# A change to a kernel

A Trainium2 kernel in Tile. Each change is traced through the code before it is run; then its result is given, and at the end why.

## The inputs

From the reference program:

~~~python
D_MODEL = 1024
BATCH = 1
SEQ = 1024
DEPTH = 2
GRID_W = 64
CTX_LEN = 256
N_MIXERS = 4
EPS = 1e-6
ROPE_THETA = 10000.0
Q_BLOCK = 128
FNET_GROUPS = 8
FNET_GROUP_DIM = D_MODEL // FNET_GROUPS
DIFF_HEAD_DIM = 64
DIFF_HEADS = D_MODEL // (2 * DIFF_HEAD_DIM)
HGRN_EXPAND = 128
HGRN_HEADS = D_MODEL // HGRN_EXPAND
HGRN_HEAD_V = D_MODEL // HGRN_HEADS
HGRN_FORGET_DIM = HGRN_HEADS * HGRN_EXPAND
HGRN_CHUNK = 64
GQA_HEAD_DIM = 128
GQA_Q_HEADS = D_MODEL // GQA_HEAD_DIM
GQA_KV_HEADS = 2
GQA_GROUP = GQA_Q_HEADS // GQA_KV_HEADS
D_FF = -(-8 * D_MODEL // (3 * 256)) * 256
N_FNET_LAYERS = len(range(0, DEPTH, N_MIXERS))
N_DIFF_LAYERS = len(range(1, DEPTH, N_MIXERS))
N_HGRN_LAYERS = len(range(2, DEPTH, N_MIXERS))
N_GQA_LAYERS = len(range(3, DEPTH, N_MIXERS))
kernel_name = 'hybrid_interleaved_dit_trunk'
_drawn_inputs = setup_inputs
def setup_inputs(seed: int = 0) -> dict:
    key = jax.random.key(seed)
    ks = iter(jax.random.split(key, 32))
    D = D_MODEL
    def nrm(shape, scale):
        return jax.random.normal(next(ks), shape, jnp.float32) * scale
    def gain(shape):
        return 1.0 + nrm(shape, 0.05)
    return {
        'x': nrm((BATCH, SEQ, D), 1.0),
        'c': nrm((BATCH, D), 1.0),
        'ctx': nrm((BATCH, CTX_LEN, D), 1.0),
        'c_ctx': nrm((D,), 1.0),
        'w_ada': nrm((DEPTH, D, 6 * D), 0.5 * D ** -0.5),
        'b_ada': nrm((DEPTH, 6 * D), 0.02),
        'norm_gain': gain((DEPTH, 2, D)),
        'ffn_w_in': nrm((DEPTH, D, 2 * D_FF), D ** -0.5),
        'ffn_w_out': nrm((DEPTH, D_FF, D), D_FF ** -0.5),
        'fnet_w_out': nrm((N_FNET_LAYERS, D, D), D ** -0.5),
        'fnet_b_out': nrm((N_FNET_LAYERS, D), 0.02),
        'diff_w_in': nrm((N_DIFF_LAYERS, D, 3 * D), D ** -0.5),
        'diff_q_gain': gain((N_DIFF_LAYERS, 2, DIFF_HEAD_DIM)),
        'diff_k_gain': gain((N_DIFF_LAYERS, 2, DIFF_HEAD_DIM)),
        'diff_lambda': nrm((N_DIFF_LAYERS, 4, DIFF_HEAD_DIM), 0.1),
        'diff_subln_gain': gain((N_DIFF_LAYERS, 2 * DIFF_HEAD_DIM)),
        'diff_w_out': nrm((N_DIFF_LAYERS, D, D), D ** -0.5),
        'hgrn_w_in': nrm((N_HGRN_LAYERS, D, 5 * D), D ** -0.5),
        'hgrn_lower_bound': nrm((2, DEPTH, HGRN_FORGET_DIM), 1.0),
        'hgrn_norm_gain': gain((N_HGRN_LAYERS, HGRN_HEAD_V)),
        'hgrn_w_out': nrm((N_HGRN_LAYERS, D, D), D ** -0.5),
        'gqa_w_in': nrm((N_GQA_LAYERS, D, (GQA_Q_HEADS + 2 * GQA_KV_HEADS) * GQA_HEAD_DIM), D ** -0.5),
        'gqa_q_gain': gain((N_GQA_LAYERS, GQA_HEAD_DIM)),
        'gqa_k_gain': gain((N_GQA_LAYERS, GQA_HEAD_DIM)),
        'gqa_w_out': nrm((N_GQA_LAYERS, D, D), D ** -0.5),
    }
def setup_inputs(seed=0):
    import zlib
    import numpy as np
    out = dict(_drawn_inputs(seed))
    spreads = {}
    factors = {'fnet_b_out': 8.0,
     'diff_q_gain': 8.0,
     'diff_k_gain': 8.0,
     'diff_lambda': 4.231,
     'diff_subln_gain': 5.649}
    for name, (base, spread) in spreads.items():
        noise = np.random.default_rng([zlib.crc32(name.encode()), seed]).standard_normal(out[name].shape)
        drawn = base * np.exp(spread * noise) if base else spread * noise
        out[name] = __import__('jax').numpy.asarray(drawn.astype(out[name].dtype))
    for name, factor in factors.items():
        out[name] = (out[name] * factor).astype(out[name].dtype)
    return out
~~~

## The kernel

This version passes the check below. Parts that the changes do not touch are left out, as marked.

~~~python
import math
from contextlib import ExitStack
import numpy as np
import concourse.bass as bass
import concourse.tile as tile
from concourse import mybir
from concourse.masks import make_identity
F32 = mybir.dt.float32
F32R = mybir.dt.float32r
BF16 = mybir.dt.bfloat16
I32 = mybir.dt.int32
AF = mybir.ActivationFunctionType
ALU = mybir.AluOpType
AX = mybir.AxisListType
PSUM = bass.MemoryType.PSUM
DRAM = bass.MemoryType.DRAM
P = 128
D = 1024
NC = D // P
L = 1024
LC = 256
T = L + LC
# ... lines 23 to 28 left out
TGS = [(0, 512, 0), (512, 512, 0), (1024, 256, 1)]
def trunk(tc, a, dbg=None, stop=99):
    nc = tc.nc
    V, S, G, PE = nc.vector, nc.scalar, nc.gpsimd, nc.tensor
    es = ExitStack()
    cst = es.enter_context(tc.tile_pool(name="cst", bufs=1))
    dram = es.enter_context(tc.tile_pool(name="scratch", bufs=1, space=DRAM))
    def r32(ap):
        return ap.bitcast(F32)
    def mm3(out, wh, wl, mh, ml, start, stop):
        PE.matmul(out, wh, mh, start=start, stop=False)
        PE.matmul(out, wh, ml, start=False, stop=False)
        PE.matmul(out, wl, mh, start=False, stop=stop)
    def split(hl, src, lo_eng=None):
        S.activation(out=hl[:, 0], in_=src, func=AF.Copy)
        (lo_eng or V).tensor_tensor(out=hl[:, 1], in0=src, in1=r32(hl[:, 0]), op=ALU.subtract)
    def rsqrt_ops(y, v, t, steps=3):
        yi = y.bitcast(I32)
        V.tensor_scalar(yi, v.bitcast(I32), 1, None, op0=ALU.logical_shift_right)
        yield
        V.tensor_scalar(yi, yi, -1, 0x5F3759DF, op0=ALU.mult, op1=ALU.add)
        yield
        for _ in range(steps):
            V.tensor_tensor(out=t, in0=y, in1=y, op=ALU.mult)
            yield
            V.scalar_tensor_tensor(out=t, in0=t, scalar=-0.5, in1=v, op0=ALU.mult, op1=ALU.mult)
            yield
            V.scalar_tensor_tensor(out=y, in0=t, scalar=1.5, in1=y, op0=ALU.add, op1=ALU.mult)
            yield
    def run(*gens):
        gens = list(gens)
        while gens:
            for g in list(gens):
                try:
                    next(g)
# ... lines 64 to 67 left out
    pend = []
    def later(n, fn):
        pend.append([n, fn])
    def tick(n=1):
        for _ in range(n):
            due = []
            for p in pend:
                p[0] -= 1
                if p[0] <= 0:
                    due.append(p)
            for p in due:
                pend.remove(p)
                p[1]()
    def flush():
        while pend:
            tick()
    ident = cst.tile([P, P], F32, name="ident")
    make_identity(nc, ident)
    identr = cst.tile([P, P], F32R, name="identr")
    V.tensor_copy(identr, ident)
    ones = cst.tile([P, P], F32, name="ones")
    V.memset(ones, 1.0)
    main = ExitStack()
    ps = main.enter_context(tc.tile_pool(name="ps", bufs=8, space=PSUM, reuse_waits="tile"))
    wp = main.enter_context(tc.tile_pool(name="wp", bufs=8))
    sp = main.enter_context(tc.tile_pool(name="sp", bufs=4))
    up = main.enter_context(tc.tile_pool(name="up", bufs=1))
    turn = [0]
    def unit(k, dtype=F32R):
        return up.tile([P, 2, 512], dtype, name=f"un{k}", bufs=1)
    def bank():
# ... lines 99 to 105 stand in the diff
    def u2():
        return up.tile([P, 2, 256], F32R, name="u2", bufs=10)
    def s2():
        return sp.tile([P, 512], F32, name="s2", bufs=4)
    def whl():
        return wp.tile([P, 2, 512], F32R, name="whl", bufs=8)
    def wbig(name):
        return wp.tile([P, 1024], F32, name=name, tag="whl", bufs=8)
    def wload(src, lo_eng=None):
        raw = wp.tile([P, 512], F32, name="raw", bufs=3)
        if len(src.shape) == 3:
            nc.sync.dma_start(raw.rearrange("p (a b) -> p a b", a=src.shape[1]), src)
# ... lines 118 to 120 left out
        split(w, raw, lo_eng)
# ... lines 122 to 125 left out
    fm = ph1.enter_context(tc.tile_pool(name="fm", bufs=1, side="right"))
    mo = fm.tile([P, 2, 4, 512], F32R, name="mo")
    me = fm.tile([P, 2, 2, 512], F32R, name="me")
    mc = fm.tile([P, 2, 2, 256], F32R, name="mc")
    cs = cst.tile([P, 2, P], F32, name="cs")
    PAIRS = (0, 2, 1, 3)
    xs_ = {}
    for n, i in enumerate(PAIRS):
# ... lines 134 to 136 left out
        G.dma_start(mo[:, :, i], a["dfto"][:, i * P:(i + 1) * P, :].rearrange("s p k -> p s k"))
        if n % 2:
            j = n // 2
            G.dma_start(me[:, :, j], a["dfte"][:, j * P:(j + 1) * P, :].rearrange("s p k -> p s k"))
    rows1 = fm.tile([112, P], F32, name="rows1")
    rows2 = fm.tile([41, P], F32, name="rows2")
# ... lines 143 to 149 left out
    cond = cst.tile([P, NC, 2], F32, name="cond")
    bada = [vec[:, 16:64], vec[:, 64:112]]
    gain = [[vec[:, 112 + 16 * l + 8 * m:120 + 16 * l + 8 * m] for m in range(2)] for l in range(2)]
    fnet_b = vec[:, 144:152]
    subln = vec[:, 152:153]
    mods = [cst.tile([P, 2, 48], F32, name=f"mods{l}") for l in range(2)]
    def vectors():
        pv = bank()
        PE.transpose(out=pv[:, 0:112], in_=rows1, identity=ident[:112, :112])
        PE.transpose(out=pv[:, 112:153], in_=rows2, identity=ident[:41, :41])
        V.tensor_copy(vec, pv[:, 0:153])
        S.activation(out=cond[:, :, 0], in_=vec[:, 0:8], func=AF.Silu)
        S.activation(out=cond[:, :, 1], in_=vec[:, 8:16], func=AF.Silu)
    def ada_pe(l, half):
        pp = bank(), bank()
        n = 0
        for ch in range(NC):
            for q in range(2):
                w = wp.tile([P, 512], F32, name="wada", tag="raw" if n % 5 < 3 else "araw", bufs=3 if n % 5 < 3 else 2)
                n += 1
                c0 = half * 1024 + q * 512
                nc.sync.dma_start(w, a["w_ada"][l, ch * P:(ch + 1) * P, c0:c0 + 512])
                PE.matmul(pp[q][0:2, :], cond[:, ch, :], w, start=ch == 0, stop=ch == NC - 1)
                yield
        ms = [s2() for _ in range(2)]
        for q in range(2):
            V.tensor_copy(ms[q][0:2, :], pp[q][0:2, :])
        yield
        pt = bank()
        for k in range(8):
            PE.transpose(out=pt[:, 2 * k:2 * k + 2], in_=ms[k // 4][0:2, (k % 4) * P:(k % 4 + 1) * P], identity=ident[0:2, 0:2])
        V.tensor_tensor(out=mods[l][:, :, half * 8:half * 8 + 8], in0=pt[:, 0:16].rearrange("p (k c) -> p c k", c=2),
                        in1=bada[l][:, half * 8:half * 8 + 8].unsqueeze(1).broadcast_to([P, 2, 8]), op=ALU.add)
    def ada_steps(l, blk, conds, dve, wbuf=None, abuf=None, ahead=1, lag=2):
        accs = {c: abuf(c) if abuf else wp.tile([P, 512], F32, name=f"acc{c}", bufs=1) for c in conds}
        ws = {}
        def araw(name):
            return wp.tile([P, 512], F32, name=name, tag="araw", bufs=2)
        def load(ch):
            if ch < NC:
# ... lines 190 to 203 stand in the diff
            load(ch + ahead)
            yield None
            w = ws[ch]
            for c in conds:
                sc = cond[:, ch, c:c + 1]
                if ch == 0:
                    S.activation(out=accs[c], in_=w, func=AF.Copy, scale=sc)
                elif c in dve:
                    V.scalar_tensor_tensor(out=accs[c], in0=w, scalar=sc, in1=accs[c], op0=ALU.mult, op1=ALU.add)
                else:
                    pr = araw("prod") if wbuf else w if c == conds[-1] else wp.tile([P, 512], F32, name="prod", bufs=1)
                    S.activation(out=pr, in_=w, func=AF.Copy, scale=sc)
                    G.tensor_tensor(out=accs[c], in0=accs[c], in1=pr, op=ALU.add)
        if abuf:
# ... lines 218 to 222 left out
    def ada_chain(l, blks, dve=(), done=None):
        late = []
        def finish():
            blk, fin = late.pop()
            fin()
            if done:
                done(blk)
        for blk, conds, *kw in blks:
            n = 0
            for fin in ada_steps(l, blk, conds, dve, **(kw[0] if kw else {})):
                if fin:
                    late.append((blk, fin))
                    break
                n += 1
                if late and n == 5:
                    finish()
                yield True
            else:
                if done:
                    done(blk)
        while late:
            for _ in range(3):
                yield True
            finish()
    def pump(g, n):
        for _ in range(n):
            if next(g, "end") == "end":
                return
    def mod(l, c, kind):
        return mods[l][:, c, kind * 8:kind * 8 + 8]
    def amul(l, c, which):
        t = cst.tile([P, NC], F32, name=f"amul{l}{c}{which}")
        V.scalar_tensor_tensor(out=t, in0=mod(l, c, 1 + 3 * which), scalar=1.0, in1=gain[l][which],
                               op0=ALU.add, op1=ALU.mult)
        return t
    fds = {dh: [unit(8 * dh + k) for k in range(8)] for dh in range(2)}
    xcs = []
    for i in range(2):
        x = unit(16 + i, F32).rearrange("p s d -> p (s d)")
        nc.sync.dma_start(x, xc[i * P:(i + 1) * P, :])
        xcs.append(x)
        if i == 0:
            G.dma_start(mc, a["dftc"].rearrange("s (i p) k -> p s i k", p=P))
            nc.sync.dma_start(cs, a["dftg"].rearrange("m p k -> p m k"))
# ... lines 267 to 274 left out
    def rstd_ops(nm):
        ss = rs[nm]
        V.tensor_scalar(ss[:, 0], ss[:, 0], 1.0 / D, EPS, op0=ALU.mult, op1=ALU.add)
# ... lines 278 to 280 left out
    def fold(i, dh):
        xa, xb = (xs_[i, h][:, dh * 512:(dh + 1) * 512] for h in range(2))
        r = rs[f"x{i}"][:, 1]
        S.activation(out=xb, in_=xb, func=AF.Copy, scale=r[:, 1:2])
        V.tensor_scalar(xa, xa, r[:, 0:1], None, op0=ALU.mult)
        yield
        f = s2()
        V.tensor_tensor(out=f, in0=xa, in1=xb, op=ALU.subtract)
        yield
        fo[i, dh] = fds[dh][i]
        S.activation(out=fo[i, dh][:, 0], in_=f, func=AF.Copy)
        G.tensor_tensor(out=xa, in0=xa, in1=xb, op=ALU.add)
        yield
        V.tensor_tensor(out=fo[i, dh][:, 1], in0=f, in1=r32(fo[i, dh][:, 0]), op=ALU.subtract)
        yield
        if i >= 2:
# ... lines 297 to 299 left out
            for m, op in enumerate((ALU.add, ALU.subtract)):
                f = s2()
                G.tensor_tensor(out=f, in0=x0, in1=xa, op=op)
                fs.append(f)
            for m in range(2):
                u = fe[m, j, dh] = fds[dh][4 + 2 * j + m]
                S.activation(out=u[:, 0], in_=fs[m], func=AF.Copy)
                V.tensor_tensor(out=u[:, 1], in0=fs[m], in1=r32(u[:, 0]), op=ALU.subtract)
                yield
    uo, ue = {}, {}
    def odd_mm(pt, i, dc):
        u = fo[i, dc // 4]
        dsl = slice((dc % 4) * P, (dc % 4 + 1) * P)
        mm3(pt, u[:, 0, dsl], u[:, 1, dsl], mo[:, 0, i], mo[:, 1, i], i == PAIRS[0], i == PAIRS[-1])
    def even_mm(dc):
        pt = bank()
        dsl = slice((dc % 4) * P, (dc % 4 + 1) * P)
        for m in range(2):
            msl = slice(m * 256, (m + 1) * 256)
            for j in range(2):
                u = fe[m, j, dc // 4]
                mm3(pt[:, msl], u[:, 0, dsl], u[:, 1, dsl], me[:, 0, j, msl], me[:, 1, j, msl], j == 0, j == 1)
        return pt
    def uslot(dc, e):
        return unit((18, 19, 20, 0, 1, 2, 3, 4)[2 * dc + e]) if dc < 4 else whl()
    def even_evac(dc, pt):
        u = ue[dc] = uslot(dc, 1)
        p3 = pt.rearrange("p (m k) -> p m k", m=2)
        hl = [u[:, s].rearrange("p (k m) -> p m k", m=2) for s in range(2)]
        S.activation(out=hl[0], in_=p3, func=AF.Copy)
        V.tensor_tensor(out=hl[1], in0=p3, in1=r32(hl[0]), op=ALU.subtract)
    def odd_evac(dc, pt):
        uo[dc] = uslot(dc, 0)
        split(uo[dc], pt)
    ada_sc = ada_pe(0, 1)
    half = []
    def own_buf(k):
        if not half:
            for u in (2, 3, 4, 16, 17):
# ... lines 339 to 346 stand in the diff
    run(rstd_ops(f"x{PAIRS[0]}"))
    for n, i in enumerate(PAIRS):
        run(fold(i, 0))
        if n == 0:
            pts = {dc: bank() for dc in range(4)}
        if n == 3:
            vectors()
            pump(ada_sc, 16)
        for dc in range(4):
            odd_mm(pts[dc], i, dc)
        if n < 3:
            nx = PAIRS[n + 1]
            squares([xs_[nx, h] for h in range(2)], f"x{nx}")
            run(rstd_ops(f"x{nx}"), fold(i, 1))
        else:
            run(fold(i, 1))
    for dc in range(4):
# ... lines 364 to 370 stand in the diff
            odd_mm(pt, i, dc)
        odd_evac(dc, pt)
        even_evac(dc, even_mm(dc))
        if dc == 4:
            pump(ada_sc, 1)
        if dc == 5:
            pump(ada_sc, 1)
            A1.extend(amul(0, c, 0) for c in range(2))
        if dc == 6:
            squares(xcs, "c")
            run(rstd_ops("c"))
    fc = {}
    for dq in range(4):
        for i in range(2):
            dsl = slice(dq * 256, (dq + 1) * 256)
            hl = fc[i, dq] = u2()
            r = rs["c"][:, 1, i:i + 1]
            S.activation(out=hl[:, 0], in_=xcs[i][:, dsl], func=AF.Copy, scale=r)
            V.scalar_tensor_tensor(out=hl[:, 1], in0=xcs[i][:, dsl], scalar=r, in1=r32(hl[:, 0]),
# ... lines 390 to 395 stand in the diff
            f = fc[i, dc // 2]
# ... lines 397 to 449 stand in the diff
        for j in range(n // P):
            x = wbig("xr")
            nc.sync.dma_start(x, (xc if c else xl)[(0 if c else t0) + j * P:(0 if c else t0) + (j + 1) * P, :])
            xs.append(x)
        return xs
# ... lines 455 to 465 stand in the diff
            for c in range(2):
                A2[c] = amul(0, c, 1)
            while waiting:
                waiting.pop(0)()
    def shift():
        sh = sp.tile([P, NC, 2], F32, name="sh", bufs=1)
        for c in range(2):
            V.tensor_scalar(sh[:, :, c], mod(0, c, 0), 16.0 if c else 32.0, None, op0=ALU.mult)
        pz = bank()
        for k in range(NC):
            PE.matmul(pz[:, 2 * k:2 * k + 2], cs[:, 0], sh[:, k], start=True, stop=True)
        V.tensor_tensor(out=y0, in0=y0, in1=pz[:, 0:16].rearrange("p (k c) -> p c k", c=2), op=ALU.add)
        hl = sp.tile([P, 2, 2, NC], F32R, name="y0hl", bufs=1)
        V.tensor_copy(hl[:, 0], y0)
        V.tensor_tensor(out=hl[:, 1], in0=y0, in1=r32(hl[:, 0]), op=ALU.subtract)
# ... lines 481 to 496 stand in the diff
    XT = xp.tile([P, NC, T], F32, name="XT")
    def xturn(g, xs):
        t0, n, c = TGS[g]
        for k in range(NC):
            pt = bank()
# ... lines 502 to 508 stand in the diff
        for k in range(NC):
            xk = XT[:, k, t0:t0 + n]
            if k == 0:
                S.activation(out=acc, in_=xk, func=AF.Square)
# ... lines 513 to 519 stand in the diff
                PE.matmul(pt[:, 2 * j:2 * j + 2], acc[:, j * P:(j + 1) * P], ones[:, 0:2], start=True, stop=True)
            sm = sp.tile([P, 3, 8], F32, name="sm", bufs=2)
            v, y, t = sm[:, 0, 0:nt], sm[:, 1, 0:nt], sm[:, 2, 0:nt]
            V.tensor_scalar(v, pt[:, 0:2 * nt:2], 1.0 / D, EPS, op0=ALU.mult, op1=ALU.add)
            rsqrt(y, v, t)
            dg = s2()[:, 0:n].rearrange("p (j q) -> p j q", j=nt)
            V.tensor_tensor(out=dg, in0=ident.unsqueeze(1).broadcast_to([P, nt, P]),
                            in1=y.unsqueeze(2).broadcast_to([P, nt, P]), op=ALU.mult)
            later(d2, lambda: apply(dg))
        def apply(dg):
            rb = bank()[:, 0:n]
            PE.matmul(rb, ones, dg.rearrange("p j q -> p (j q)"), start=True, stop=True)
            for k in range(NC):
                tt = s2()[:, 0:n]
                V.scalar_tensor_tensor(out=tt, in0=XT[:, k, t0:t0 + n], scalar=Am[:, k:k + 1], in1=rb,
                                       op0=ALU.mult, op1=ALU.mult)
# ... lines 536 to 581 stand in the diff
        def win(f):
            return [[wload(a["ffn_w_in"][l, h * 512:(h + 1) * 512, c0:c0 + P].rearrange("(k p) n -> p k n", p=P))
                     for h in range(2)] for c0 in (f * P, DFF + f * P)]
        def gate_up(f, wu, gs):
            sil = {}
            for part in range(2):
                for g in gs:
                    n = TGS[g][1]
                    pt = bank()[:, 0:n]
                    for k in range(NC):
                        ksl = slice((k % 4) * P, (k % 4 + 1) * P)
                        w = wu[part][k // 4]
                        mm3(pt, w[:, 0, ksl], w[:, 1, ksl], hs[g][k][:, 0], hs[g][k][:, 1], k == 0, k == NC - 1)
                    if part == 0:
                        sil[g] = s2()[:, 0:n]
                        S.activation(out=sil[g], in_=pt, func=AF.Silu)
                    else:
                        V.tensor_tensor(out=sil[g], in0=pt, in1=sil[g], op=ALU.mult)
                        acts[f, g] = u4a() if n == 512 else u2()
                        split(acts[f, g], sil[g])
                    tick()
        def wout(fs):
            return {(f, h): wload(a["ffn_w_out"][l, f * P:(f + 1) * P, h * 512:(h + 1) * 512]) for h in range(2) for f in fs}
        def down(fs, wo, g):
            t0, n, c = TGS[g]
            for nn in range(NC):
                nsl = slice((nn % 4) * P, (nn % 4 + 1) * P)
                pt = bank()[:, 0:n]
                for f in fs:
                    w = wo[f, nn // 4]
                    mm3(pt, w[:, 0, nsl], w[:, 1, nsl], acts[f, g][:, 0], acts[f, g][:, 1], f == fs[0], f == fs[-1])
                xs = XT[:, nn, t0:t0 + n]
                V.scalar_tensor_tensor(out=xs, in0=pt, scalar=gmod[c][:, nn:nn + 1], in1=xs, op0=ALU.mult, op1=ALU.add)
                if nn % 4 == 3:
                    tick()
        for b, fs in enumerate(blocks[:-2]):
# ... lines 618 to 627 stand in the diff
            per_block(b)
            wo = wout(fs)
            for g in tgs:
                down(fs, wo, g)
        fa, fb = NF - 2, NF - 1
        gate_up(fa, win(fa), tgs)
        per_block(NF // 2 - 1)
        wb = win(fb)
        wo = None
        for g in tgs:
            gate_up(fb, wb, (g,))
            if wo is None:
                wo = wout((fa, fb))
            down((fa, fb), wo, g)
            flush()
            after(g)
    xres = dram.tile([P, NC, L], F32, name="xres")
    h1 = {}
    A3 = {}
    def mods1(blk):
        if blk == 3:
            for c in range(2):
                A3[c] = amul(1, c, 0)
    ada1_ = ada_chain(1, [(blk, (0, 1) if blk < 4 else (0,)) for blk in range(12)], done=mods1)
    def pace(g):
        def step():
# ... lines 654 to 659 stand in the diff
                pass
            pace(ada1_)
    def after0(g):
        t0, n, c = TGS[g]
        if c == 0:
            nc.sync.dma_start(xres[:, :, t0:t0 + n], XT[:, :, t0:t0 + n])
        h1[g] = hunits(g)
        norm_mod(g, A3[c], mod(1, c, 0), h1[g], d1=3, d2=1)
    ffn(0, ORD, hs, [mod(0, c, 5) for c in range(2)], ada1, after0)
    if dbg and "XT0b" in dbg:
        nc.sync.dma_start(dbg["XT0b"], XT)
    kD = dram.tile([2 * H, P, T], F32, name="kD")
    qD = dram.tile([2 * H, P, L], F32, name="qD")
    vD = dram.tile([2, T, D], F32, name="vD")
    def qkv_w(cb):
        return [wload(a["diff_w_in"][0, k * P:(k + 1) * P, cb * 512:(cb + 1) * 512]) for k in range(NC)]
    def qkv_mm(t, ws):
        g, tl = (t // 4, t % 4)
        tsl = slice(tl * P, (tl + 1) * P)
        pt = bank()
        for k in range(NC):
            hk = h1[g][k]
            PE.matmul(pt, hk[:, 0, tsl], ws[k][:, 0], start=k == 0, stop=False)
            PE.matmul(pt, hk[:, 0, tsl], ws[k][:, 1], start=False, stop=False)
            PE.matmul(pt, hk[:, 1, tsl], ws[k][:, 0], start=False, stop=k == NC - 1)
        return pt
    def v_tile(t, cb, ws):
        pt = qkv_mm(t, ws)
        vv = u4()
        split(vv, pt)
        nc.sync.dma_start(vD[:, t * P:(t + 1) * P, (cb - 4) * 512:(cb - 3) * 512].rearrange("s p e -> p s e"), r32(vv))
        tick()
    ws = qkv_w(4)
    for t in (4, 5, 6, 7, 0, 1, 2, 3, 8, 9):
        if t in (0, 8):
            flush()
        v_tile(t, 4, ws)
    flush()
# ... lines 698 to 704 left out
    for j, nm in enumerate(("diff_q_gain", "diff_k_gain")):
        nc.sync.dma_start(gns[:, j, :], a[nm].rearrange("o c d -> o (c d)").broadcast_to([P, P]))
    V.tensor_scalar(gns[:, 0, :], gns[:, 0, :], HD ** -0.5, None, op0=ALU.mult)
    for j in range(2):
        for s in range(2):
            for cc in range(2):
                V.tensor_tensor(out=tabs[:, j, s, :, cc * HD:(cc + 1) * HD], in0=rope[:, s],
                                in1=gns[:, j, cc * HD:(cc + 1) * HD].unsqueeze(1).broadcast_to([P, 8, HD]), op=ALU.mult)
    def q2(nm, bufs=2):
        return qp.tile([P, 512], F32, name=nm, bufs=bufs)
    def qk_tiles(ts, cb, typ, ws):
        n = len(ts)
        sm = sp.tile([P, 3, 16], F32, name="smq", bufs=2)
        pts = []
        for i, t in enumerate(ts):
            pt = qkv_mm(t, ws)
            sq = q2("sq")
            S.activation(out=sq, in_=pt, func=AF.Square)
            V.tensor_reduce(out=sm[:, 0, 8 * i:8 * i + 8], in_=sq.rearrange("p (b d) -> p b d", b=8), axis=AX.X, op=ALU.add)
# ... lines 724 to 747 left out
        def fin(t, hl):
# ... lines 749 to 754 left out
            dst = (qD if typ == 0 else kD)
# ... lines 756 to 775 left out
    pss = ph4.enter_context(tc.tile_pool(name="pss", bufs=2, space=PSUM, reuse_waits="tile"))
# ... lines 777 to 780 left out
    V.tensor_tensor(out=lpp, in0=lp[:, 0:4:2], in1=lp[:, 1:4:2], op=ALU.mult)
    ls = cst.tile([P, 4], F32, name="ls")
    V.tensor_reduce(out=ls[:, 0:2], in_=lpp, axis=AX.X, op=ALU.add)
    S.activation(out=ls[:, 2:4], in_=ls[:, 0:2], func=AF.Exp)
    nlam = cst.tile([P, 1], F32, name="nlam")
    V.tensor_tensor(out=nlam, in0=ls[:, 3:4], in1=ls[:, 2:3], op=ALU.subtract)
# ... lines 787 to 810 left out
    def qk_units(h, qg):
# ... lines 812 to 822 left out
        def unit(j, c):
            jsl = slice(j * P, (j + 1) * P)
            col = lambda i: st[:, i, j:j + 1]
            sc = pss.tile([P, 2, 512], F32, name="sc")
            for bk in range(2):
                scores(sc[:, bk], c, jsl, slice(bk * 512, (bk + 1) * 512))
            if c == 0:
                ct[j] = pst.tile([P, 2, LC], F32, name="ct", bufs=1)
                for cc in range(2):
                    scores(ct[j][:, cc], cc, jsl, slice(L, T))
            e = ap.tile([P, T], F32, name=f"e{c}", bufs=NE[c])
            V.tensor_scalar(e[:, 0:L], sc.rearrange("p a b -> p (a b)"), -1.0, 3.0e38, op0=ALU.mult, op1=ALU.min, accum_out=col(c))
            V.tensor_scalar(e[:, L:T], ct[j][:, c], -1.0, col(c), op0=ALU.mult, op1=ALU.min, accum_out=col(4 + c))
            S.activation(out=e, in_=e, func=AF.Exp, scale=-1.0, bias=col(4 + c), accum_out=col(10 + c))
            es_[c] = e
            if c == 1:
                V.reciprocal(col(12), col(11))
                V.scalar_tensor_tensor(out=col(12), in0=col(12), scalar=nlam, in1=col(10), op0=ALU.mult, op1=ALU.mult)
                if j in POOLM:
                    G.tensor_tensor(out=es_[1], in0=es_[1], in1=col(12).broadcast_to([P, T]), op=ALU.mult)
                else:
                    S.activation(out=es_[1], in_=es_[1], func=AF.Copy, scale=col(12))
                G.tensor_tensor(out=es_[0], in0=es_[0], in1=es_[1], op=ALU.add)
                wts[j] = es_[0]
        return [lambda j=j, c=c: unit(j, c) for j in range(4) for c in range(2)], st, wts
    posts = {}
    def post(h, qg, po, st):
# ... lines 850 to 852 left out
        of = ap.tile([P, 512], F32, name="of", bufs=1)
        S.activation(out=of, in_=po, func=AF.Copy)
        def p1():
            pt = pst.tile([P, 512], F32, name="pt")
            for j in range(4):
                PE.transpose(out=pt[:, j * P:(j + 1) * P], in_=of[:, j * P:(j + 1) * P], identity=ident)
            on = ap.tile([P, 512], F32, name="on", bufs=2)
# ... lines 860 to 876 left out
        def p2(q, on):
            pt = pst.tile([P, 512], F32, name="pt")
# ... lines 879 to 883 left out
            S.activation(out=oT[q, h], in_=pt, func=AF.Copy, scale=sg)
        later(2, p1)
# ... lines 886 to 894 left out
    def advance(target):
        nonlocal done
        while done < target:
# ... lines 898 to 905 left out
    for gi, (h, qg) in enumerate(groups):
# ... lines 907 to 909 left out
        for kt in range(10):
            pt = pst.tile([P, 512], F32, name="pt")
            for j in range(4):
                PE.transpose(out=pt[:, j * P:(j + 1) * P], in_=wts[j][:, kt * P:(kt + 1) * P], identity=ident)
            wt = ap.tile([P, 2, 512], F32R, name="wt", bufs=3)
            split(wt, pt)
            advance(8 * (gi + 1) + LEAD + (8 * (kt + 1) + 9) // 10)
            PE.matmul(po, vs[:, 0, kt], wt[:, 0], start=kt == 0, stop=False)
            PE.matmul(po, vs[:, 1, kt], wt[:, 0], start=False, stop=False)
            PE.matmul(po, vs[:, 0, kt], wt[:, 1], start=False, stop=kt == 9)
            tick()
        post(h, qg, po, st)
    flush()
# ... lines 923 to 929 left out
    wp = ph5.enter_context(tc.tile_pool(name="wp5", bufs=8, reuse_waits="tile"))
    sp = ph5.enter_context(tc.tile_pool(name="sp5", bufs=6, reuse_waits="tile"))
    up5 = ph5.enter_context(tc.tile_pool(name="up5", bufs=8, reuse_waits="tile"))
    def osplit(g):
        os_ = []
        for k in range(NC):
            o = up5.tile([P, 2, 512], F32R, name="u4a", bufs=8)
            split(o, oT[g, k])
            os_.append(o)
        return os_
    xp = ph5.enter_context(tc.tile_pool(name="xp5", bufs=1, side="right", reuse_waits="tile"))
    XT = xp.tile([P, NC, L], F32, name="XT5")
    A4 = amul(1, 0, 1)
    hs = {}
    for g in range(2):
# ... lines 945 to 951 stand in the diff
    if dbg and "XT1a" in dbg:
        nc.sync.dma_start(dbg["XT1a"], XT)
    out = a["out"].rearrange("o t d -> (o t) d")
    def store(g):
        t0, n, c = TGS[g]
        for j in range(n // P):
            tsl = slice(t0 + j * P, t0 + (j + 1) * P)
            o = wp.tile([P, 2, 512], F32, name="o", tag="raw2", bufs=2)
            for q in range(2):
                pt = bank()
                for k in range(4):
                    PE.transpose(out=pt[:, k * P:(k + 1) * P], in_=XT[:, q * 4 + k, tsl], identity=ident)
                (S.copy if q else V.tensor_copy)(out=o[:, q], in_=pt)
            nc.sync.dma_start(out[tsl, :], o.rearrange("p a b -> p (a b)"))
    ffn(1, (0, 1), hs, [mod(1, 0, 5)], lambda b: None, store)
    flush()
# ... lines 968 to 977 left out
def consts():
    l = np.arange(512)[:, None]
    def cols(c, s, n):
        w = 2 * np.pi / n
        return lambda rows: np.concatenate([np.cos(w * ((rows * c) % n)), np.sin(w * ((rows * s) % n))], axis=1)
    me = np.concatenate([cols(4 * np.arange(129), 4 * np.arange(1, 128), 1024)(l[:256]),
                         cols(4 * np.arange(128) + 2, 4 * np.arange(128) + 2, 1024)(l[:256])], axis=1) / 32
# ... lines 985 to 992 left out
    an = np.concatenate([(t // 64).astype(f32)[:, None] * inv, (t % 64).astype(f32)[:, None] * inv], axis=1).astype(f32)
# ... lines 994 to 996 left out
_INS = ["x", "c", "ctx", "c_ctx", "w_ada", "b_ada", "norm_gain", "ffn_w_in", "ffn_w_out", "fnet_w_out", "fnet_b_out",
        "diff_w_in", "diff_q_gain", "diff_k_gain", "diff_lambda", "diff_subln_gain", "diff_w_out"]
# ... lines 999 to 1011 left out
~~~

## The check

Each version is built for the chip and then run in the instruction-level simulator with its race detector on. The run must end, and the outputs must be finite and agree with the reference within bounds. A version can fail by a data race, a semaphore race, a deadlock, NaN or inf, wrong values, a read of memory that it has not written, or a refusal by the build. The simulator fills memory that was never written with NaN and refuses most reads of bytes that still belong to an earlier tile. Tile gives a tile its slot at its first write; tiles of one tag take their slots in the order in which the code first writes them, while other ready work may be reordered; a deadlock over slots is found when the kernel is built.

## Change 1, to the kernel above

~~~diff
--- before.py
+++ after.py
@@ -99,7 +99,7 @@
         return ps.tile([P, 512], F32, name="ps")
     def u4():
         turn[0] += 1
-        return unit((0, 1, 18, 19, 20)[turn[0] % 5])
+        return unit((2, 3, 4, 16, 17)[turn[0] % 5])
     def u4a():
         return u4() if up5 is None else up5.tile([P, 2, 512], F32R, name="u4a", bufs=8)
     up5 = None
@@ -190,14 +190,13 @@
                 ws[ch] = wbuf(ch) if wbuf else araw("aw")
                 nc.sync.dma_start(ws[ch], a["w_ada"][l, ch * P:(ch + 1) * P, blk * 512:(blk + 1) * 512])
         def fin():
-            pt = bank()
-            nn = len(conds)
-            for i, c in enumerate(conds):
+            for c in conds:
+                pt = bank()
                 for j in range(4):
-                    PE.matmul(pt[:, 8 * i + 2 * j:8 * i + 2 * j + 2], accs[c][:, j * P:(j + 1) * P], ones[:, 0:2], start=True, stop=True)
-            V.tensor_tensor(out=mods[l][:, conds[0]:conds[0] + nn, blk * 4:blk * 4 + 4],
-                            in0=pt[:, 0:8 * nn:2].rearrange("p (c j) -> p c j", j=4),
-                            in1=bada[l][:, blk * 4:blk * 4 + 4].unsqueeze(1).broadcast_to([P, nn, 4]), op=ALU.add)
+                    PE.transpose(out=pt[:, j * P:(j + 1) * P], in_=accs[c][:, j * P:(j + 1) * P], identity=ident)
+                dst = mods[l][:, c, blk * 4:blk * 4 + 4]
+                V.tensor_reduce(out=dst, in_=pt.rearrange("p (j d) -> p j d", j=4), axis=AX.X, op=ALU.add)
+                V.tensor_tensor(out=dst, in0=dst, in1=bada[l][:, blk * 4:blk * 4 + 4], op=ALU.add)
         for ch in range(ahead):
             load(ch)
         for ch in range(NC):
@@ -339,8 +338,8 @@
                 t = unit(u, F32)
                 half.extend(t[:, s] for s in range(2))
         return half[k]
-    own = [{"wbuf": lambda ch: own_buf(4 + ch % 6), "abuf": lambda c, n=n: own_buf(2 * n + c), "ahead": 5} for n in range(2)]
-    ada0 = ada_chain(0, [(4, (0, 1)), (5, (0, 1))] + [(blk, (0, 1), own[n % 2]) for n, blk in enumerate((0, 1, 6, 7, 8, 9))]
+    own = [{"wbuf": lambda ch: own_buf(4 + ch % 6), "abuf": lambda c, n=n: own_buf(2 * n + c), "ahead": 3} for n in range(2)]
+    ada0 = ada_chain(0, [(blk, (0, 1), own[n % 2]) for n, blk in enumerate((0, 1, 6, 7, 8, 9))]
                      + [(10, (0, 1)), (11, (0, 1))], dve=(0,), done=lambda blk: ada_done(blk))
     pts = {}
     squares([xs_[PAIRS[0], h] for h in range(2)], f"x{PAIRS[0]}")
@@ -364,7 +363,6 @@
         odd_evac(dc, pts[dc])
         even_evac(dc, even_mm(dc))
     A1 = []
-    gbd = []
     for dc in range(4, 8):
         pt = bank()
         for i in PAIRS:
@@ -390,6 +388,8 @@
                                    op0=ALU.mult, op1=ALU.subtract)
     yts = {}
     y0 = cst.tile([P, 2, NC], F32, name="y0")
+    csu = fm.tile([P, 2, 2, P], F32R, name="csu")
+    split(csu, cs)
     def ctx_dft(dc):
         pt = bank()
         for i in range(2):
@@ -397,53 +397,56 @@
             dsl = slice((dc % 2) * P, (dc % 2 + 1) * P)
             mm3(pt[:, 0:256], f[:, 0, dsl], f[:, 1, dsl], mc[:, 0, i], mc[:, 1, i], i == 0, i == 1)
         uc = sp.tile([P, 2, 256], F32R, name="uc", tag="s2", bufs=4)
-        split(uc, pt[:, 0:256])
+        sc = A1[1][:, dc:dc + 1]
+        S.activation(out=uc[:, 0], in_=pt[:, 0:256], func=AF.Copy, scale=sc)
+        V.scalar_tensor_tensor(out=uc[:, 1], in0=pt[:, 0:256], scalar=sc, in1=r32(uc[:, 0]), op0=ALU.mult, op1=ALU.subtract)
         return uc
     def group_mats(dc):
-        out = []
-        for c in range(2):
-            m = fm.tile([P, 2, 2, P], F32R, name=f"csa{c}", bufs=2)
-            sc = A1[c][:, dc:dc + 1]
-            S.activation(out=m[:, 0], in_=cs, func=AF.Copy, scale=sc)
-            V.scalar_tensor_tensor(out=m[:, 1], in0=cs, scalar=sc, in1=r32(m[:, 0]), op0=ALU.mult, op1=ALU.subtract)
-            out.append(m)
-        return out
+        m = fm.tile([P, 2, 2, P], F32R, name="csa", bufs=2)
+        sc = A1[0][:, dc:dc + 1]
+        S.activation(out=m[:, 0], in_=cs, func=AF.Copy, scale=sc)
+        V.scalar_tensor_tensor(out=m[:, 1], in0=cs, scalar=sc, in1=r32(m[:, 0]), op0=ALU.mult, op1=ALU.subtract)
+        return m
     def group_dft(dc, uc, ms):
-        def group(out, m, u, sl, c=0):
-            mm3(out, ms[c][:, 0, m], ms[c][:, 1, m], u[:, 0, sl], u[:, 1, sl], True, True)
+        def group(out, mat, m, u, sl):
+            mm3(out, mat[:, 0, m], mat[:, 1, m], u[:, 0, sl], u[:, 1, sl], True, True)
         y2 = unit(16 + dc % 2, F32)
         pp, pq = bank(), bank()
-        group(pp[:, 0:258], 0, ue[dc], slice(0, 258))
-        group(pq[:, 0:256], 1, ue[dc], slice(256, 512))
-        q = s2()
-        S.activation(out=q[:, 0:255], in_=pq[:, 1:256], func=AF.Copy)
-        V.tensor_copy(y2[:, :, 0:1].rearrange("p a b -> p (a b)"), pp[:, 0:257:256])
-        V.tensor_tensor(out=y2[:, 0, 2:512:2], in0=pp[:, 1:256], in1=q[:, 0:255], op=ALU.subtract)
-        V.tensor_tensor(out=y2[:, 1, 510:0:-2], in0=pp[:, 1:256], in1=q[:, 0:255], op=ALU.add)
+        group(pp[:, 0:258], ms, 0, ue[dc], slice(0, 258))
+        group(pq[:, 0:256], ms, 1, ue[dc], slice(256, 512))
+        pr = fm.tile([P, 512], F32, name="gp", bufs=2)
+        p, q = pr[:, 0:257], pr[:, 257:512]
+        S.activation(out=q, in_=pq[:, 1:256], func=AF.Copy)
+        S.activation(out=p, in_=pp[:, 0:257], func=AF.Copy)
         pp = bank()
-        group(pp[:, 0:256], 0, uo[dc], slice(0, 256))
-        group(pp[:, 256:512], 1, uo[dc], slice(256, 512))
-        q = s2()
-        S.activation(out=q[:, 0:256], in_=pp[:, 256:512], func=AF.Copy)
-        V.tensor_tensor(out=y2[:, 0, 1:512:2], in0=pp[:, 0:256], in1=q[:, 0:256], op=ALU.subtract)
-        V.tensor_tensor(out=y2[:, 1, 511:0:-2], in0=pp[:, 0:256], in1=q[:, 0:256], op=ALU.add)
+        group(pp[:, 0:256], ms, 0, uo[dc], slice(0, 256))
+        group(pp[:, 256:512], ms, 1, uo[dc], slice(256, 512))
+        o = s2()
+        V.tensor_copy(o, pp)
+        G.tensor_copy(y2[:, :, 0:1].rearrange("p a b -> p (a b)"), p[:, 0:257:256])
+        G.tensor_tensor(out=y2[:, 1, 510:0:-2], in0=p[:, 1:256], in1=q[:, 0:255], op=ALU.add)
+        G.tensor_tensor(out=y2[:, 1, 511:0:-2], in0=o[:, 0:256], in1=o[:, 256:512], op=ALU.add)
+        G.tensor_tensor(out=y2[:, 0, 2:512:2], in0=p[:, 1:256], in1=q[:, 0:255], op=ALU.subtract)
+        G.tensor_tensor(out=y2[:, 0, 1:512:2], in0=o[:, 0:256], in1=o[:, 256:512], op=ALU.subtract)
         G.tensor_copy(y0[:, 0, dc:dc + 1], y2[:, 0, 0:1])
-        for g in (1, 0):
-            yts[g, dc] = unit(8 + dc if g else (5, 6, 7, 18, 19, 20, 0, 1)[dc])
-            split(yts[g, dc], y2[:, g])
         pp = bank()
-        group(pp[:, 0:256], 0, uc, slice(0, 256), 1)
-        group(pp[:, 256:512], 1, uc, slice(0, 256), 1)
+        group(pp[:, 0:256], csu, 0, uc, slice(0, 256))
+        group(pp[:, 256:512], csu, 1, uc, slice(0, 256))
         q = s2()
         S.activation(out=q[:, 1:128], in_=pp[:, 385:512], func=AF.Copy)
-        yc = q[:, 256:512]
+        yc = ycs[:, dc % 2]
         V.tensor_copy(yc[:, 0:129:128], pp[:, 0:129:128])
         V.tensor_tensor(out=yc[:, 1:128], in0=pp[:, 1:128], in1=q[:, 1:128], op=ALU.subtract)
         V.tensor_tensor(out=yc[:, 255:128:-1], in0=pp[:, 1:128], in1=q[:, 1:128], op=ALU.add)
         G.tensor_copy(y0[:, 1, dc:dc + 1], yc[:, 0:1])
-        y = u2()
-        split(y, yc)
-        yts[2, dc] = y
+        def rest():
+            for g in (1, 0):
+                yts[g, dc] = unit(8 + dc if g else (5, 6, 7, 18, 19, 20, 0, 1)[dc])
+                split(yts[g, dc], y2[:, g])
+            y = u2()
+            split(y, yc)
+            yts[2, dc] = y
+        return rest
     def xload(g):
         t0, n, c = TGS[g]
         xs = []
@@ -455,11 +458,11 @@
     gb = cst.tile([P, 2, NC], F32, name="gb")
     A2 = {}
     waiting = []
+    ada_g = ada_pe(0, 2)
+    def g1_done():
+        for c in range(2):
+            V.tensor_tensor(out=gb[:, c], in0=mod(0, c, 2), in1=fnet_b, op=ALU.mult)
     def ada_done(blk):
-        if blk == 5:
-            for c in range(2):
-                V.tensor_tensor(out=gb[:, c], in0=mod(0, c, 2), in1=fnet_b, op=ALU.mult)
-            gbd.append(1)
         if blk == 1:
             shift()
         if blk == 9:
@@ -481,16 +484,23 @@
         for c in range(2):
             for k in range(NC):
                 G.tensor_copy(yts[2 * c, k][:, :, 0:1], hl[:, :, c, k:k + 1])
-    prev = None
+    ycs = sp.tile([P, 2, 256], F32, name="ycs", tag="nacc", bufs=1)
+    prev = rest = None
     xr = {}
     for dc in range(NC + 1):
         cur = (ctx_dft(dc), group_mats(dc)) if dc < NC else None
         if dc:
-            group_dft(dc - 1, *prev)
-            pump(ada0, 3 if dc <= 4 else 2)
+            nxt = group_dft(dc - 1, *prev)
+            if rest:
+                rest()
+            rest = nxt
+            pump(ada_g, 3 if dc < 7 else 1)
+            if dc == 8:
+                g1_done()
         if dc == 6:
             xr[1] = xload(1)
         prev = cur
+    rest()
     ph1.close()
     ph2 = ExitStack()
     xp = ph2.enter_context(tc.tile_pool(name="xp", bufs=1, side="right", reuse_waits="tile"))
@@ -502,7 +512,8 @@
             for j, x in enumerate(xs):
                 PE.transpose(out=pt[:, j * P:(j + 1) * P], in_=x[:, k * P:(k + 1) * P], identity=ident)
             S.activation(out=XT[:, k, t0:t0 + n], in_=pt[:, 0:n], func=AF.Identity, bias=gb[:, c, k:k + 1])
-    def norm_mod(g, Am, sh, hs, d1=3, d2=1):
+    ready = set()
+    def norm_mod(g, Am, sh, hs, d1=3, d2=1, pool=False):
         t0, n, c = TGS[g]
         nt = n // P
         acc = sp.tile([P, 512], F32, name="nacc", bufs=1)[:, 0:n]
@@ -513,7 +524,7 @@
             else:
                 sq = s2()[:, 0:n]
                 S.activation(out=sq, in_=xk, func=AF.Square)
-                V.tensor_tensor(out=acc, in0=acc, in1=sq, op=ALU.add)
+                (G if pool else V).tensor_tensor(out=acc, in0=acc, in1=sq, op=ALU.add)
         def rstd():
             pt = bank()
             for j in range(nt):
@@ -536,46 +547,54 @@
                 S.activation(out=hs[k][:, 0], in_=tt, func=AF.Identity, bias=sh[:, k:k + 1])
                 V.scalar_tensor_tensor(out=hs[k][:, 1], in0=tt, scalar=sh[:, k:k + 1], in1=r32(hs[k][:, 0]),
                                        op0=ALU.add, op1=ALU.subtract)
+            ready.add(id(hs))
         later(d1, rstd)
     def out_units(w, n):
         return [wload(w[h * 512:(h + 1) * 512, n * P:(n + 1) * P].rearrange("(k p) n -> p k n", p=P)) for h in range(2)]
-    def proj_resid(g, w, ins, gmod, each=None):
-        t0, n, c = TGS[g]
+    def proj_resid(gs, w, ins, gmod, each=None):
         for nn in range(NC):
             wu = out_units(w, nn)
-            pt = bank()[:, 0:n]
-            for k in range(NC):
-                ksl = slice((k % 4) * P, (k % 4 + 1) * P)
-                mm3(pt, wu[k // 4][:, 0, ksl], wu[k // 4][:, 1, ksl], ins[k][:, 0], ins[k][:, 1], k == 0, k == NC - 1)
-            xs = XT[:, nn, t0:t0 + n]
-            V.scalar_tensor_tensor(out=xs, in0=pt, scalar=gmod[c][:, nn:nn + 1], in1=xs, op0=ALU.mult, op1=ALU.add)
+            for g in gs:
+                t0, n, c = TGS[g]
+                pt = bank()[:, 0:n]
+                for k in range(NC):
+                    ksl = slice((k % 4) * P, (k % 4 + 1) * P)
+                    mm3(pt, wu[k // 4][:, 0, ksl], wu[k // 4][:, 1, ksl], ins(g, k)[:, 0], ins(g, k)[:, 1], k == 0, k == NC - 1)
+                xs = XT[:, nn, t0:t0 + n]
+                V.scalar_tensor_tensor(out=xs, in0=pt, scalar=gmod[c][:, nn:nn + 1], in1=xs, op0=ALU.mult, op1=ALU.add)
             if each:
                 each(nn)
             tick()
     def hunits(g):
-        return [u2() if g == 2 else unit(8 + k if g else (2, 3, 4, 5, 6, 7, 16, 17)[k]) for k in range(NC)]
+        return [u2() if g == 2 else unit(8 + k if g else (5, 6, 7, 18, 19, 20, 0, 1)[k]) for k in range(NC)]
     g1 = [mod(0, c, 2) for c in range(2)]
-    while not gbd:
-        next(ada0)
     hs = {}
     ORD = (1, 0, 2)
     def fnet_norm(g):
         hs[g] = hunits(g)
-        norm_mod(g, A2[TGS[g][2]], mod(0, TGS[g][2], 3), hs[g])
-    xturn(1, xr[1])
-    for n, g in enumerate(ORD):
-        nx = ORD[n + 1] if n < 2 else None
-        def each(nn):
-            pump(ada0, 4)
-            if nx is not None and nn == 1:
-                xr[nx] = xload(nx)
-            if nx is not None and nn == 5:
-                xturn(nx, xr[nx])
-        proj_resid(g, a["fnet_w_out"][0], [yts[g, k] for k in range(NC)], g1, each)
+        norm_mod(g, A2[TGS[g][2]], mod(0, TGS[g][2], 3), hs[g], *((3, 1) if g else (3, 1)), pool=True)
+    def when_ready(g):
         if A2:
             fnet_norm(g)
         else:
-            waiting.append(lambda g=g: fnet_norm(g))
+            waiting.append(lambda: fnet_norm(g))
+    def each1(nn):
+        pump(ada0, 4)
+        if nn == 1:
+            xr[0] = xload(0)
+        if nn == 5:
+            xturn(0, xr[0])
+            xr[2] = xload(2)
+        if nn == 7:
+            xturn(2, xr[2])
+    xturn(1, xr[1])
+    proj_resid((1,), a["fnet_w_out"][0], lambda g, k: yts[g, k], g1, each1)
+    when_ready(1)
+    proj_resid((0, 2), a["fnet_w_out"][0], lambda g, k: yts[g, k], g1, lambda nn: pump(ada0, 4 if nn < 6 else 1))
+    while not A2:
+        next(ada0)
+    for g in (0, 2):
+        when_ready(g)
     def ffn(l, tgs, hs, gmod, per_block, after):
         blocks = [tuple(range(2 * b, 2 * b + 2)) for b in range(NF // 2 - 1)] + [(NF - 2,), (NF - 1,)]
         acts = {}
@@ -618,10 +637,10 @@
             if b == 0:
                 wus = [win(f) for f in fs]
                 for g in tgs:
+                    while id(hs[g]) not in ready:
+                        tick()
                     for f in fs:
                         gate_up(f, wus[f], (g,))
-                    if g != tgs[-1] and pend:
-                        flush()
             else:
                 for f in fs:
                     gate_up(f, win(f), tgs)
@@ -654,6 +673,7 @@
             if next(g, "end") != "end":
                 later(1, step)
         step()
+    pace(ada0)
     def ada1(b):
         if b == 0:
             for _ in ada0:
@@ -945,7 +965,8 @@
         t0, n, c = TGS[g]
         nc.sync.dma_start(XT[:, :, t0:t0 + n], xres[:, :, t0:t0 + n])
     for g in range(2):
-        proj_resid(g, a["diff_w_out"][0], osplit(g), [mod(1, 0, 2)])
+        os_ = osplit(g)
+        proj_resid((g,), a["diff_w_out"][0], lambda g, k: os_[k], [mod(1, 0, 2)])
         hs[g] = [(op.tile([P, 2, 512], F32R, name="h5", tag="oT") if g else up5.tile([P, 2, 512], F32R, name="h5"))
                  for _ in range(NC)]
         norm_mod(g, A4, mod(1, 0, 3), hs[g])
~~~

### Trace

1. The hunks, in order.
- `u4` moves to units (2,3,4,16,17).
- `fin` in `ada_steps` uses one bank per condition, with transposes and a `tensor_reduce`.
- `own` has `ahead` 3, and blocks 4 and 5 leave `ada0`. `gbd` goes.
- `csu` is added in `fm`; `uc` is scaled by `A1[1]`; `group_mats` makes one `csa` matrix. `group_dft` uses `gp`, `o` and Pool adds, and returns `rest`.
- `ada_g = ada_pe(0, 2)` and `g1_done` replace blocks 4 and 5. `ycs` takes tag `nacc`.
- `norm_mod` gets `ready` and `pool`; `proj_resid` takes several groups; `hunits(0)` changes units.
- Groups 0 and 2 are projected together, then normed one after the other.
- `ffn` ticks until `ready` where it used to flush. `pace(ada0)` is added. Layer 1 passes `os_`.

2. `fin`: is the sum the same? `accs[c]` holds column sums still spread over partitions. The transpose puts column j*128+p on partition p, and the reduce over d adds the 128 partials. `dst` is [P,4], as is `bada[l][:, blk*4:blk*4+4]`. PSUM is read by VectorE only. Equal values.

3. Does `ada_g` finish before `g1_done`? `ada_pe` yields 16 times for the matmuls and once after the copies, then ends on call 18. `pump(ada_g, 3 if dc < 7 else 1)` gives 18 calls by dc=6. It writes mods columns 16:24, which is `mod(0, c, 2)`. `g1_done` runs at dc=8. Its two accumulator banks leave six for the rest, enough for the four of `group_dft` and the one of `ctx_dft`.

4. `group_dft` shapes: p is 257 wide and q 255, filling `gp`'s 512. `y2[:, 1, 510:0:-2]` and `y2[:, 0, 2:512:2]` have 255 elements; the odd slices have 256; column 0 comes from `p[:, 0:257:256]`. All 1024 are written. The Pool operands are SBUF. The Trainium skill's PSUM page forbids GpSimd on PSUM, and `V.tensor_copy(o, pp)` with the two activations does the evacuation.

5. Is the context scale equivalent? `pt` of `ctx_dft` has channels on partitions, and the group matmul contracts over them, so scaling `uc` rows equals scaling matrix rows. The low part is sc*pt minus the high part. Sound.

6. Deferred `rest`: at dc=3, `group_dft(2)` writes unit 16 and `ycs[:, 0]`; `rest` of 0, which read those bytes, ran at dc=2. At dc=8, `group_dft(7)` runs, then `rest` of 6, and the last `rest()` follows the loop. Units 18, 19, 20, 0, 1 are rewritten only after the `ue`/`uo` tiles in them were read (unit 18 for dc=3, last read in `group_dft(0)`).

7. Space: `fm` printed tiles are 16384+8192+4096+512+512 plus 2048+4096+4096 = 39936 bytes. `XT` later takes 8*1280*4 = 40960 bytes on the same side over the same pools. Printed `fm` is 1024 bytes below that; unseen `fm` tiles are left out.

8. Units 2, 3, 4, 16, 17: `own_buf` holds them first from `each1`, after the last `y2` reader. `u4` first takes them in `gate_up`, after block 9, the last block with `own`. `hunits(0)` takes the `yts[0]` units after their last read. No overlap.

9. Ticks around the norms. `ada_steps` yields None eight times per block. Lines 218 to 222, after `if abuf:`, are left out; `ada_chain` breaks on a yielded `fin`, and the printed `late and n == 5` does the delaying. With eight steps per block, six own blocks take 48 calls, and block 9's `finish` falls on call 53, in block 10. Shift (block 1) falls on call 21, inside the first projection's 32 calls, before `yts[0]` and `yts[2]` are read.

10. Where is call 53? `proj_resid((1,))` gives 32; the second gives 4 each, so 52 after nn=4. Call 53 is at nn=5: `A2` is filled and `waiting.pop(0)()` runs `fnet_norm(1)`, with `later(3, rstd)`. Ticks of nn=5, 6, 7 bring `rstd` of group 1 at nn=7, which writes `dg` and does `later(1, apply)`. Then `when_ready(0)` and `when_ready(2)` run with no tick between.

11. Question: can `acc` of group 2 get its slot? `acc = sp.tile([P, 512], F32, name="nacc", bufs=1)`. Its first write waits for the release of group 0's `acc`, read by the matmuls in `rstd` of group 0, three ticks ahead. This alone is no cycle, since other ready work may go first. The question is what is written before that `rstd`.

12. Follow on. `ffn` loads weights, then for g=1 runs `while id(hs[g]) not in ready: tick()`. One tick runs `apply(1)`, which adds the id; group 0's count is then 2. `gate_up(f, ..., (1,))` follows, with one tick after part 0 and one after part 1; `rstd` of group 0 is traced only there, after two banks of `gate_up`.

13. Slots of tag `s2` (four), in code order: seven `sq` of group 0, seven `sq` of group 2, then `tt` of `apply(1)`. Four `sq` of group 2 can fill the slots. The fifth needs one released, and its reader is `(G if pool else V).tensor_tensor(out=acc, in0=acc, in1=sq, op=ALU.add)`, which needs group 2's `acc`. So `tt` waits for group 2's `acc`, which waits for group 0's `rstd` matmul.

14. What does that matmul wait for? Its `pt = bank()` is of tag `ps`, first written after `gate_up`'s `pt`. That first write is `mm3(pt, ..., hs[g][k][:, 0], ...)` with g=1, k=0, reading `hs[1][0]`, which `apply(1)` makes from `tt`. The loop closes: `tt` → sixth-and-later `sq` → `acc` of group 2 → `rstd` of group 0 → bank order → `gate_up` → `hs[1]` → `tt`. Reordering cannot open it, as each edge is data, a slot, or first-write order within a tag.

15. Does anything break it? The removed `flush()` came only after `gate_up`; `pace(ada0)` queues steps but its printed lines do not tick; `win` does not tick. If the unseen lines yielded extra steps per own block, all three norms would come together, their `rstd` calls would fall in one tick before `gate_up`, and the loop would not form. That is the remaining doubt.

16. Layer 1: `lambda g, k: os_[k]` is used within its own loop trip, so late binding is harmless.

17. Weighing: arithmetic, spaces and unit reuse hold. The one fault met is the slot cycle over `nacc`, `s2` and `ps` at the start of the first FFN, found at build. The forecast is a deadlock, with doubt only on the step count of the unseen lines.

Verdict before the run: it deadlocks (chance of passing: 27 in 100).

### Result

The version deadlocked.

~~~text
DeadlockException: Deadlock detected!
Tile nacc_2660 (needed by I-2661, InstActivation from kernel.py::523) is waiting for a slot of tag 'nacc' (without tag= or offset=, a tile's tag is its name) of pool 'sp' (bufs=1); all of that tag's slots are held by nacc_2629.
Tile whl_3277 (needed by I-3278, InstActivation from kernel.py::43) is waiting for a slot of tag 'whl' (without tag= or offset=, a tile's tag is its name) of pool 'wp' (bufs=8); all of that tag's slots are held by whl_2706, whl_2711, whl_2716, whl_2721, whl_2726, whl_2731, whl_2736, whl_2741.
Tile raw_3290 (needed by I-3291, InstDMACopy from kernel.py::119) is waiting for a slot of tag 'raw' (without tag= or offset=, a tile's tag is its name) of pool 'wp' (bufs=3); all of that tag's slots are held by raw_3275, raw_3280, raw_3285.
Tile s2_2674 (needed by I-2675, InstActivation from kernel.py::526) is waiting for a slot of tag 's2' (without tag= or offset=, a tile's tag is its name) of pool 'sp' (bufs=4); all of that tag's slots are held by s2_2662, s2_2665, s2_2668, s2_2671.
Tile aw_3329 (needed by I-3330, InstDMACopy from kernel.py::191) is waiting for a slot of tag 'araw' of pool 'wp' (bufs=2); all of that tag's slots are held by aw_3271, aw_3273.
Tile acc0_3269 (needed by I-3327, InstActivation from kernel.py::209) is waiting for a slot of tag 'acc0' (without tag= or offset=, a tile's tag is its name) of pool 'wp' (bufs=1); all of that tag's slots are held by acc0_2698.
Tile acc1_3270 (needed by I-3328, InstActivation from kernel.py::209) is waiting for a slot of tag 'acc1' (without tag= or offset=, a tile's tag is its name) of pool 'wp' (bufs=1); all of that tag's slots are held by acc1_2699.
If the tiles on a line above must be live at the same time, raise bufs= for their tag or give some of them another tag.
  line 1029, in kernel: with tile.TileContext(nc) as tc:
~~~

## Trying a fix

Steps 11 to 14 found it: nacc_2660 is group 2's `acc`, held off by group 0's nacc_2629, and s2_2674 is group 2's fifth `sq`, behind s2_2662, 2665, 2668 and 2671. A repair must trace group 0's `rstd` before group 2's norm; the whl, raw, aw, acc0 and acc1 lines look like followers.

~~~diff
--- before.py
+++ after.py
@@ -594,6 +594,7 @@
     while not A2:
         next(ada0)
-    for g in (0, 2):
-        when_ready(g)
+    when_ready(0)
+    tick(3)
+    when_ready(2)
     def ffn(l, tgs, hs, gmod, per_block, after):
         blocks = [tuple(range(2 * b, 2 * b + 2)) for b in range(NF // 2 - 1)] + [(NF - 2,), (NF - 1,)]
~~~

Three ticks after group 0's norm trace `apply(1)` and then group 0's `rstd`. Its bank now precedes those of `gate_up`, so nacc_2629's reader no longer depends on `hs[1]`. `dg` of group 0 keeps one `s2` slot and leaves three. `apply(0)`, `rstd` and `apply` of group 2 fall in the four ticks of group 1's `gate_up` calls, before their outputs are read. The remaining risk is a fault hidden later, in the FFN or layer 1; a pass is likely. Chance of passing: 82 in 100.

The patched version passed the check.

The run confirms the cure on the check; it was not run on a chip. `tick(3)` orders group 0's `rstd` before group 2's first write, an order that the single `nacc` slot asks for anyway; no hunk is taken back. The sentence before the patch that a repair must trace that `rstd` before group 2's norm was too strict: tracing it after that norm but ahead of the banks of `gate_up` would also open this cycle, as step 15 argues, though no run tried it. No run tested the other hunks alone. `ready.add(id(hs))` could be mended too: a dropped list's id may be reused in layer 1, harmless there, since the printed ticks finish each norm in time.

## Why change 1 failed

The deciding rule, that tiles of one tag are first written in code order, is the checker's stated one. A tile's slot is free only after its last use, read or write; here that is a reader. A reader deferred with `later` may be traced after the first write of the next tile of that tag, as long as nothing the reader waits for depends on that next tile. Here group 0's `rstd` depended on group 2's `acc`, through first-write order, data and a slot.

In the kernel before the change, the eight ticks of group 2's `proj_resid` stood between the norms of groups 0 and 2.

On a chip. The build stops while the instructions are being ordered, so no program exists and nothing reaches a chip.

The trace in hindsight. Steps 10 to 14 decided it, and the cause is the right one. One loose detail is step 14's "sixth-and-later `sq`": those squares wait too, but the first one stalled is the fifth, as step 13 had it.

Step 9's call 53 rested on left-out lines. The ids support its order: 2629, plus one activation, seven squares of three ids and eight `hunits` tiles, reaches 2660, so nothing was traced between the two norms. `acc0_2698` comes after both, so block 11 likely began at call 59, not 57; block 10 likely took extra unseen steps, which does not move call 53. Step 15's doubt is settled: the norms did not come together. The patched version spaces the last two by three ticks, and it passed.

To carry over. When norms that share a one-slot accumulator are issued back to back with deferred readers, count the ticks to each reader and list every tag's first writes in code order. A reader deferred past a consumer of an earlier group's result can close a slot cycle.
